# A change to a kernel

A Trainium2 kernel in Tile. Each change is traced through the code before it is run; then its result is given, and at the end why.

## The inputs

From the reference program:

~~~python
D_MODEL = 1024
BATCH = 1
SEQ = 1024
DEPTH = 2
SSD_HEAD_DIM = 64
SSD_WIDTH = D_MODEL
SSD_HEADS = SSD_WIDTH // SSD_HEAD_DIM
SSD_GROUPS = 4
SSD_STATE = 128
SSD_CONV = 4
SSD_CHUNK = 128
SSD_CONV_CH = SSD_WIDTH + 2 * SSD_GROUPS * SSD_STATE
DA_QK_DIM = 64
DA_V_DIM = 128
DA_HEADS = D_MODEL // DA_V_DIM
DA_QK_WIDTH = DA_HEADS * 2 * DA_QK_DIM
DA_WIDTH = DA_HEADS * DA_V_DIM
Q_BLOCK = 128
REL_BUCKETS = 32
REL_MAX_DIST = 128
EVEN_SPLITS = (SSD_WIDTH, SSD_CONV_CH, SSD_HEADS, DA_QK_WIDTH, DA_QK_WIDTH, DA_WIDTH, DA_WIDTH)
EVEN_IN = sum(EVEN_SPLITS)
EVEN_MIX = SSD_WIDTH + DA_WIDTH
HG_HEAD_DIM = 128
HG_WIDTH = 2 * D_MODEL
HG_HEADS = HG_WIDTH // HG_HEAD_DIM
HG_CHUNK = 16
ODD_IN = 4 * HG_WIDTH
N_EVEN = (DEPTH + 1) // 2
N_ODD = DEPTH // 2
EPS = 1e-6
kernel_name = "ssd_diffattn_hgrn2_hybrid"
_first_inputs = setup_inputs
_narrow_inputs = setup_inputs
~~~

The reference program's inputs, by name, type and shape:

~~~text
x: float32 [1, 1024, 1024]
norm_w: float32 [2, 1024]
final_norm_w: float32 [1024]
rel_bias: float32 [32, 8]
even_w_in: float32 [1, 1024, 7184]
even_w_out: float32 [1, 2048, 1024]
conv_w: float32 [1, 4, 2048]
conv_b: float32 [1, 2048]
dt_bias: float32 [1, 16]
A_log: float32 [1, 16]
D_skip: float32 [1, 16]
ssd_norm_w: float32 [1, 1024]
lambda_q1: float32 [1, 64]
lambda_k1: float32 [1, 64]
lambda_q2: float32 [1, 64]
lambda_k2: float32 [1, 64]
subln_w: float32 [1, 128]
odd_w_in: float32 [1, 1024, 8192]
odd_w_out: float32 [1, 2048, 1024]
hgrn_lower_bounds: float32 [2, 2048]
hgrn_norm_w: float32 [1, 128]
~~~

## The kernel

This version passes the check below. Parts that the changes do not touch are left out, as marked.

~~~python
import math
from contextlib import ExitStack
import numpy as np
import concourse.bass as bass
import concourse.tile as tile
from concourse import mybir
from concourse._compat import with_exitstack
F32 = mybir.dt.float32
F32R = mybir.dt.float32r
U8 = mybir.dt.uint8
AF = mybir.ActivationFunctionType
ALU = mybir.AluOpType
PSUM = bass.MemoryType.PSUM
DRAM = bass.MemoryType.DRAM
P = 128
L = 1024
D = 1024
NT = L // P
KT = D // P
EPS = 1e-6
NEG = -1.0e30
WB = 256
# ... lines 23 to 25 left out
LAM_INIT = 0.8 - 0.6 * math.exp(-0.3 * 0)
def host_consts():
# ... lines 28 to 42 left out
    for h, lo, hi in ((1, 0, 1), (2, 0, 2), (4, 2, 4), (4, 0, 2), (8, 0, 8), (16, 8, 16), (16, 0, 8)):
# ... lines 44 to 46 left out
        reg.append(np.tile((s // (2 * h) == t // (2 * h)) & (o >= lo) & (o < hi), (1, NT)))
    c["lvmask"] = np.concatenate(reg, axis=1).astype(np.float32)
    c["dgmask"] = np.tile(s == np.arange(32)[None, :], (1, NT)).astype(np.float32)
    return c
SLOTS = {
# ... lines 52 to 56 left out
BANKS = {"pj": (1, 2), "s1": (1, 2), "big": (2, 2)}
def bc(ap, shape):
    return ap.broadcast_to(shape)
class Net:
    def __init__(self, ctx, tc, a):
        self.tc, self.nc, self.a = tc, tc.nc, a
        nc = self.nc
        self.const = ctx.enter_context(tc.tile_pool(name="const", bufs=1))
        self.dram = ctx.enter_context(tc.tile_pool(name="dram", bufs=1, space=DRAM))
        self.sb = ctx.enter_context(tc.tile_pool(name="sb", bufs=1))
        self.sm = ctx.enter_context(tc.tile_pool(name="sm", bufs=4))
        self.pp = ctx.enter_context(tc.tile_pool(name="pp", bufs=1, space=PSUM))
        self.wspecs, self.wtiles, self.wpos = [], {}, 0
        self.mhalf = self.const.tile([P, 16], F32, name="mhalf")
        nc.gpsimd.memset(self.mhalf, -0.5)
        self.ident = self.const.tile([P, P], F32, name="ident")
        nc.sync.dma_start(self.ident, a["ident"])
    def t(self, tag, shape, dt=F32):
        assert int(np.prod(shape[1:])) * (1 if dt == U8 else 4) <= SLOTS[tag][0], (tag, shape)
        return self.sb.tile(list(shape), dt, name=tag, tag=tag, bufs=SLOTS[tag][1])
    def ps(self, tag, shape=None):
        n, b = BANKS[tag]
        return self.pp.tile(shape or [P, n * 512], F32, name=tag, tag=tag, bufs=b)
    def _wprep(self, i):
        if i >= len(self.wspecs) or i in self.wtiles:
            return
        nc = self.nc
        src, row0, cols = self.wspecs[i]
        wid = sum(n for _, n in cols)
        kt = KT * WB // wid
        hi = self.t("w_hi", [P, kt, wid], F32R)
        lo = self.t("w_lo", [P, kt, wid], F32R)
        for q in range(2):
            raw = self.t("w_raw", [P, kt // 2, wid])
            k0 = q * (kt // 2)
            o = 0
            for c0, n in cols:
                nc.sync.dma_start(
                    raw[:, :, o:o + n],
                    src[row0 + k0 * P:row0 + (k0 + kt // 2) * P, c0:c0 + n].rearrange(
                        "(k p) n -> p k n", p=P))
                o += n
            hq, lq = hi[:, k0:k0 + kt // 2, :], lo[:, k0:k0 + kt // 2, :]
            nc.scalar.copy(hq, raw)
            nc.vector.tensor_tensor(lq, raw, hq.bitcast(F32), op=ALU.subtract)
        self.wtiles[i] = (hi, lo)
    def wnext(self):
        i = self.wpos
        self.wpos += 1
        self._wprep(i)
        self._wprep(i + 1)
        return self.wtiles[i]
    def rstd(self, dst, ss, scale, eps):
        nc = self.nc
        n = ss.shape[-1]
        t = self.sm.tile([P, 16], F32, name="rs_t", bufs=2)
        nc.vector.tensor_scalar(t[:, :n], ss, scale, eps, op0=ALU.mult, op1=ALU.add)
        nc.gpsimd.tensor_tensor(dst, t[:, :n], self.mhalf[:, :n], op=ALU.pow)
    def alloc_u(self):
        return ([self.t("u", [P, L], F32R) for _ in range(KT)],
                [self.t("u", [P, L], F32R) for _ in range(KT)])
    def u_block(self, u, k, hf, blocks, wcol):
        nc = self.nc
        pt = self.ps("s1")
        for j in range(4):
            nc.tensor.transpose(out=pt[:, j * P:(j + 1) * P], in_=blocks[j], identity=self.ident)
        sl = slice(hf * 512, hf * 512 + 512)
        nc.scalar.activation(u[0][k][:, sl], pt, AF.Identity, scale=wcol)
        nc.vector.scalar_tensor_tensor(u[1][k][:, sl], pt, wcol, u[0][k][:, sl].bitcast(F32),
                                       op0=ALU.mult, op1=ALU.subtract)
    def mm_cm(self, out, w, mt, u, hf):
        nc = self.nc
        (wh, wl), (uh, ul) = w, u
        sl = slice(hf * 512, hf * 512 + 512)
        ms = slice(mt * P, mt * P + P)
        n = 0
        for k in range(KT):
            for ww, uu in ((wh, uh), (wh, ul), (wl, uh)):
                nc.tensor.matmul(out, lhsT=ww[:, k, ms], rhs=uu[k][:, sl],
                                 start=(n == 0), stop=(n == 3 * KT - 1))
                n += 1
    def mm_tm(self, out, w, uh, ul):
        nc = self.nc
        wh, wl = w
        kt = len(uh)
        for k in range(kt):
            for j, (uu, ww) in enumerate(((uh, wh), (uh, wl), (ul, wh))):
                nc.tensor.matmul(out, lhsT=uu[k], rhs=ww[:, k, :],
                                 start=(k == 0 and j == 0), stop=(k == kt - 1 and j == 2))
# ... lines 146 to 152 left out
                pj = self.ps("pj")
# ... lines 154 to 159 left out
    def proj_gate(self, u, tags):
# ... lines 161 to 163 left out
        for mt in range(2):
# ... lines 165 to 167 left out
                pj = self.ps("pj")
# ... lines 169 to 171 left out
        return gs
    def silu2(self, out, pj, view=lambda z: z):
        nc = self.nc
        th = self.t("th", [P, 512])
        nc.scalar.activation(th, pj, AF.Tanh, scale=0.5)
        nc.vector.scalar_tensor_tensor(out, view(th), 1.0, view(pj), op0=ALU.add, op1=ALU.mult)
def setup_rows(S):
    nc, a, const = S.nc, S.a, S.const
    S.triu = const.tile([P, P], F32, name="triu")
    nc.sync.dma_start(S.triu, a["triu"])
    S.ones = const.tile([P, P], F32, name="ones")
# ... lines 183 to 190 left out
    rows = S.t("wT", [P, 2, P])
    o, at = 0, {}
    for name, ap, k in plan:
        nc.sync.dma_start(rows[o:o + k, 0, :], ap)
        at[name] = slice(o, o + k)
# ... lines 196 to 200 left out
    cols = const.tile([P, n], F32, name="cols")
    nc.vector.tensor_copy(cols, pt[:, :n])
    S.norm_c = cols[:, at["norm_w"]]
    S.ssdw = cols[:, at["ssd_norm_w"]]
    S.cols, S.at = cols, at
    S.convw = const.tile([P, 4, 16], F32, name="convw")
    nc.vector.tensor_scalar(S.convw.rearrange("p w k -> p (w k)"), pt[:, P:P + 64], 0.5, None,
                            op0=ALU.mult)
    S.convb = const.tile([P, 16], F32, name="convb")
    nc.vector.tensor_scalar(S.convb, cols[:, at["conv_b"]], 0.5, None, op0=ALU.mult)
def setup_rest(S):
    nc, a, const = S.nc, S.a, S.const
    cols, at = S.cols, S.at
    S.dcol = const.tile([P, 8], F32, name="dcol")
    for hh in range(2):
        nc.gpsimd.dma_start(S.dcol[64 * hh:64 * hh + 64], bc(a["D_skip"][:, hh::2], [64, 8]))
    S.subw = const.tile([P, 1], F32, name="subw")
    nc.vector.tensor_scalar(S.subw, cols[:, at["subln_w"]], 0.5 * (1.0 - LAM_INIT), None, op0=ALU.mult)
    S.hgw = const.tile([P, 1], F32, name="hgw")
# ... lines 220 to 224 left out
    nc.vector.tensor_tensor(t[:, 0], b0, b1, op=ALU.max)
    nc.vector.tensor_tensor(t[:, 1], b0, t[:, 0], op=ALU.subtract)
    nc.vector.tensor_tensor(t[:, 2], b1, t[:, 0], op=ALU.subtract)
    nc.scalar.activation(t[:, 1:3], t[:, 1:3], AF.Exp)
    nc.vector.tensor_tensor(t[:, 3], t[:, 1], t[:, 2], op=ALU.add)
# ... lines 230 to 232 left out
    nc.vector.tensor_tensor(t[:, 5], t[:, 1], t[:, 2], op=ALU.add)
    nc.vector.tensor_tensor(t[:, 5], t[:, 5], t[:, 1], op=ALU.subtract)
    S.fB = const.tile([P, 16], F32, name="fB")
    S.fA = const.tile([P, 16], F32, name="fA")
    S.fN = const.tile([P, 16], F32, name="fN")
# ... lines 238 to 241 left out
    for i, nm in enumerate(("lambda_q1", "lambda_k1", "lambda_q2", "lambda_k2")):
        nc.gpsimd.dma_start(lq[:, i, :], bc(a[nm], [P, 64]))
    ls = pk[:, 512:514]
    for i in range(2):
# ... lines 246 to 249 left out
    S.nlam = const.tile([P, 1], F32, name="nlam")
    nc.vector.tensor_tensor(S.nlam, ls[:, 1:2], ls[:, 0:1], op=ALU.subtract)
    nc.vector.tensor_scalar(S.nlam, S.nlam, -LAM_INIT, None, op0=ALU.add)
    S.far = const.tile([P, 8], F32, name="far")
    nc.gpsimd.dma_start(S.far, bc(a["rel_bias"][31:32, :], [P, 8]))
    S.tz_d = S.dram.tile([8, P * 384], F32, name="tz_d")
    relb = S.t("G", [33, 8])
    nc.gpsimd.memset(relb[32:33], 1.0)
    nc.gpsimd.dma_start(relb[0:32], a["rel_bias"])
    oh = S.t("G", [33, 384])
    nc.gpsimd.dma_start(oh, a["onehot"])
    pe = S.ps("s1")
    nc.tensor.matmul(pe[:8, :384], lhsT=relb, rhs=oh, start=True, stop=True)
    es = S.t("o", [8, 384])
    nc.scalar.copy(es, pe[:8, :384])
    nc.gpsimd.dma_start(S.tz_d.rearrange("h (p w) -> h p w", w=384), bc(es.unsqueeze(1), [8, P, 384]))
def softplus(S, out, x, ax, e, s, s2):
    nc = S.nc
# ... lines 268 to 274 left out
    K = 9
# ... lines 276 to 280 left out
def dt_stage(S, u):
    nc, a, const = S.nc, S.a, S.const
    raw = S.t("junk", [P, KT, 16])
    nc.sync.dma_start(raw, a["even_w_in"][0, :, DT0:DT0 + 16].rearrange("(k p) n -> p k n", p=P))
    w2 = S.t("cm", [P, KT, 32], F32R)
    nc.scalar.copy(w2[:, :, 0:16], raw)
    nc.vector.tensor_tensor(w2[:, :, 16:32], raw, w2[:, :, 0:16].bitcast(F32), op=ALU.subtract)
    uh, ul = u
    dsb = S.t("wT", [32, L])
    for hf in range(2):
        pd = S.ps("s1")
        n = 0
        for k in range(KT):
            for uu in (uh, ul):
                nc.tensor.matmul(pd[:32], lhsT=w2[:, k, :], rhs=uu[k][:, hf * 512:hf * 512 + 512],
                                 start=(n == 0), stop=(n == 2 * KT - 1))
                n += 1
        nc.scalar.copy(dsb[:, hf * 512:hf * 512 + 512], pd[:32])
    pt = S.ps("s1")
    for c in range(NT):
        nc.tensor.transpose(out=pt[:, c * 32:c * 32 + 32], in_=dsb[:, c * P:c * P + P],
                            identity=S.ident[:32, :32])
    ptv = pt[:, :256].rearrange("p (c n) -> p c n", n=32)
# ... lines 304 to 309 left out
    xf, avf = pk[:, 0], pk[:, 5]
    v3 = lambda z: z.rearrange("p (c h) -> p c h", h=16)
    x, av = v3(xf), v3(avf)
    nc.vector.tensor_copy(x, ptv[:, :, 0:16])
    nc.vector.tensor_tensor(x, x, ptv[:, :, 16:32], op=ALU.add)
    nc.vector.tensor_tensor(x, x, bc(dtb.unsqueeze(1), [P, NT, 16]), op=ALU.add)
    S.dt, S.acs, S.tot, S.dec = (z[:, i] for z in [S.t("ph", [P, 2, NT, 16]) for _ in range(2)] for i in range(2))
    softplus(S, S.dt.rearrange("p c h -> p (c h)"), xf, pk[:, 1], pk[:, 2], pk[:, 3], pk[:, 4])
    nc.vector.tensor_tensor(av, S.dt, bc(Ab.unsqueeze(1), [P, NT, 16]), op=ALU.mult)
    pa = S.ps("s1")
    nc.tensor.matmul(pa[:, 0:128], lhsT=S.triu, rhs=avf, start=True, stop=True)
    nc.tensor.matmul(pa[:, 128:256], lhsT=S.ones, rhs=avf, start=True, stop=True)
    nc.vector.tensor_copy(S.acs.rearrange("p c h -> p (c h)"), pa[:, 0:128])
    nc.vector.tensor_copy(S.tot.rearrange("p c h -> p (c h)"), pa[:, 128:256])
    nc.vector.tensor_tensor(S.dec, S.tot, S.acs, op=ALU.subtract)
    nc.scalar.activation(S.dec, S.dec, AF.Exp)
    nc.scalar.activation(S.tot, S.tot, AF.Exp)
    ar = S.t("p1", [16, L])
    for hf in range(2):
        pr = S.ps("s1")
        for j in range(4):
            nc.tensor.matmul(pr[:16, j * P:j * P + P], lhsT=av[:, hf * 4 + j, :], rhs=S.triu,
                             start=True, stop=True)
        nc.vector.tensor_copy(ar[:, hf * 512:hf * 512 + 512], pr[:16])
    S.acs_d = S.dram.tile([16, L], F32, name="acs_d")
    nc.sync.dma_start(S.acs_d, ar)
def ssd_proj(S, u, g):
    nc = S.nc
    def conv(w, cis):
        outs = [S.t("A", [P, L]) for _ in range(2)]
        rps = [S.t("V", [P, L]) for _ in range(2)]
        for hf in range(2):
            for mt in range(2):
                ci = cis[mt]
                pj = S.ps("pj")
                S.mm_cm(pj, w, mt, u, hf)
                sl = slice(hf * 512, hf * 512 + 512)
                nc.scalar.copy(rps[mt][:, sl], pj)
                nc.scalar.activation(outs[mt][:, sl], pj, AF.Identity, bias=S.convb[:, ci:ci + 1],
                                     scale=S.convw[:, 3, ci:ci + 1])
        for mt in range(2):
            cv, rp, ci = outs[mt], rps[mt], cis[mt]
            for k in range(2, -1, -1):
                d = 3 - k
                nc.vector.scalar_tensor_tensor(cv[:, d:], rp[:, :L - d], S.convw[:, k, ci:ci + 1], cv[:, d:],
                                               op0=ALU.mult, op1=ALU.add)
            th = S.t("p1", [P, L])
            nc.scalar.activation(th, cv, AF.Tanh)
            nc.vector.scalar_tensor_tensor(cv, th, 1.0, cv, op0=ALU.add, op1=ALU.mult)
        return outs
    xs = conv(S.wnext(), (2 * g, 2 * g + 1))
    if g == 0:
        dt_stage(S, u)
    Bt, Ct = conv(S.wnext(), (8 + g, 12 + g))
    zg = S.proj_gate(u, "AA")
    return xs, Bt, Ct, zg
def ssd_core(S, g, xs, Bt, Ct, zg, ya):
    nc = S.nc
    hs = slice(4 * g, 4 * g + 4)
    st = None
    pod = None
    for c in range(NT):
        cs = slice(c * P, c * P + P)
        R = S.t("G", [P, 4, P])
        nc.sync.dma_start(R, bc(S.acs_d[hs, cs].unsqueeze(0), [P, 4, P]))
        pt = S.ps("s1")
        nc.tensor.matmul(pt[:, 384:512], lhsT=Bt[:, cs], rhs=Ct[:, cs], start=True, stop=True)
        for b in range(2):
            nc.tensor.transpose(out=pt[:, b * P:b * P + P], in_=xs[b][:, cs], identity=S.ident)
        if c < NT - 1:
            nc.tensor.transpose(out=pt[:, 256:384], in_=Bt[:, cs], identity=S.ident)
        pk = S.t("bt" if c % 3 == 2 else "p0", [P, 1024])
        X = pk[:, 0:256].rearrange("p (h d) -> p h d", d=64)
        Xd = pk[:, 256:512].rearrange("p (h d) -> p h d", d=64)
# ... lines 384 to 388 left out
        for h in range(4):
            nc.vector.tensor_scalar(R[:, h], R[:, h], S.acs[:, c, 4 * g + h:4 * g + h + 1], 0.0,
                                    op0=ALU.subtract, op1=ALU.min)
        nc.scalar.activation(R, R, AF.Exp)
        sc = S.t("wT", [P, 4, P])
        nc.vector.tensor_tensor(sc, R, bc(cb.unsqueeze(1), [P, 4, P]), op=ALU.mult)
        if c % 2 == 0:
            pod = S.ps("big", [P, 2, 2, 256])
        j = (c % 2) * P
        for b in range(2):
            if c > 0:
                nc.tensor.matmul(pod[:, 0, b, j:j + P], lhsT=st[:, 2 * b:2 * b + 2, :], rhs=Ct[:, cs],
                                 start=True, stop=True)
            for hh in range(2):
                nc.tensor.matmul(pod[64 * hh:64 * hh + 64, 1, b, j:j + P], lhsT=X[:, 2 * b + hh],
                                 rhs=sc[:, 2 * b + hh], start=True, stop=True)
        if c < NT - 1:
            nc.gpsimd.tensor_tensor(Xd, X, bc(S.dec[:, c, hs].unsqueeze(2), [P, 4, 64]), op=ALU.mult)
            nc.scalar.copy(Bk, pt[:, 256:384])
            pu = pt[:, 0:256].rearrange("p (h d) -> p h d", d=64)
            nc.tensor.matmul(pu, lhsT=Bk, rhs=Xd, start=True, stop=True)
            if c == 0:
                nc.scalar.copy(sn, pu)
            else:
                nc.vector.tensor_tensor(sn, st, bc(S.tot[:, c, hs].unsqueeze(2), [P, 4, 64]), op=ALU.mult)
                nc.vector.tensor_tensor(sn, sn, pu, op=ALU.add)
            st = sn
        if c % 2 == 1:
            c2 = slice((c - 1) * P, (c + 1) * P)
            ea = S.t("ey", [P, 2, 256])
            for hh in range(2):
                nc.sync.dma_start(ea[64 * hh:64 * hh + 64],
                                  bc(S.acs_d[4 * g + hh:4 * g + 4:2, c2].unsqueeze(0), [64, 2, 256]))
            nc.scalar.activation(ea, ea, AF.Exp)
            t = S.t("o", [P, 2, 256])
            f = P if c == 1 else 0
            nc.vector.tensor_tensor(t[:, :, f:], pod[:, 0, :, f:], ea[:, :, f:], op=ALU.mult)
            nc.vector.tensor_tensor(t[:, :, f:], t[:, :, f:], pod[:, 1, :, f:], op=ALU.add)
            if f:
                nc.vector.tensor_copy(t[:, :, :f], pod[:, 1, :, :f])
            for b in range(2):
                nc.vector.scalar_tensor_tensor(t[:, b], xs[b][:, c2], S.dcol[:, 2 * g + b:2 * g + b + 1],
                                               t[:, b], op0=ALU.mult, op1=ALU.add)
            for b in range(2):
                nc.vector.tensor_tensor(t[:, b], t[:, b], zg[b][:, c2], op=ALU.mult)
            sq = S.t("th", [P, 2, 256])
            nc.scalar.activation(sq, t, AF.Square)
            if g == 0:
                nc.gpsimd.tensor_tensor(S.ysq[:, c2], sq[:, 0], sq[:, 1], op=ALU.add)
            else:
                for b in range(2):
                    nc.gpsimd.tensor_tensor(S.ysq[:, c2], S.ysq[:, c2], sq[:, b], op=ALU.add)
            nc.sync.dma_start(ya[2 * g:2 * g + 2, :, c2].rearrange("b p t -> p b t"), t)
def att_qk(S, u):
    nc = S.nc
    w = S.wnext()
    rows = slice(0, 64), slice(64, 128)
    qs = [S.t("A", [P, L], F32R) for _ in range(2)]
    for hf in range(2):
        sl = slice(hf * 512, hf * 512 + 512)
        pj = S.ps("pj")
        S.mm_cm(pj, w, 0, u, hf)
        for m in range(2):
            q, src = qs[m], pj[rows[m]]
            nc.scalar.activation(q[rows[m], sl], src, AF.Copy, scale=0.125)
            nc.vector.scalar_tensor_tensor(q[rows[1 - m], sl], src, 0.125, q[rows[m], sl].bitcast(F32),
                                           op0=ALU.mult, op1=ALU.subtract)
    kh = S.t("A", [P, L], F32R)
    kbs = [S.t("A", [P, L], F32R) for _ in range(2)]
    for hf in range(2):
        sl = slice(hf * 512, hf * 512 + 512)
        pj = S.ps("pj")
        S.mm_cm(pj, w, 1, u, hf)
        nc.scalar.copy(kh[:, sl], pj)
        for m in range(2):
            nc.vector.tensor_tensor(kbs[m][rows[m], sl], pj[rows[m]], kh[rows[m], sl].bitcast(F32),
                                    op=ALU.subtract)
    for m in range(2):
        nc.gpsimd.dma_start(kbs[m][rows[1 - m]], kh[rows[m]])
    return [(qs[m], kbs[m], qs[m][rows[m]], kh[rows[m]]) for m in range(2)]
def att_core(S, h, qk, V, sg, yb, tail):
    nc = S.nc
    hh = h % 2
    near = S.t("ph" if h % 2 else "cm", [P, 256])
    nc.sync.dma_start(near, S.tz_d[h, 127:127 + P * 383].rearrange("(p w) -> p w", w=383)[:, 0:256])
    def soft(i):
        n = (i + 1) * P
        isl = slice(i * P, i * P + P)
        pp, zz = [], []
        for m in range(2):
            s = S.ps("big")
            f = max(n - 256, 0)
            for k0 in range(0, n, 512):
                kn = min(512, n - k0)
                for j in range(2):
                    q, k = qk[m][2 * j:2 * j + 2]
                    nc.tensor.matmul(s[:, k0:k0 + kn], lhsT=q[:, isl], rhs=k[:, k0:k0 + kn],
                                     start=(j == 0), stop=(j == 1))
            mx = S.sm.tile([P, 1], F32, name="mx")
            p = S.t(f"p{m}", [P, L])
            nc.vector.tensor_tensor_reduce(p[:, f:n], s[:, f:n], near[:, 256 - (n - f):], 1.0, -3.0e38,
                                           op0=ALU.add, op1=ALU.max, accum_out=mx)
            if f:
                mf = S.sm.tile([P, 1], F32, name="mf")
                nc.vector.tensor_tensor_reduce(p[:, :f], s[:, :f], bc(S.far[:, h:h + 1], [P, f]), 1.0, -3.0e38,
                                               op0=ALU.add, op1=ALU.max, accum_out=mf)
                nc.vector.tensor_scalar(mx, mx, mf, -1.0, op0=ALU.max, op1=ALU.mult)
            else:
                nc.vector.tensor_scalar(mx, mx, -1.0, None, op0=ALU.mult)
            z = S.sm.tile([P, 1], F32, name=f"z{m}")
            nc.scalar.activation(p[:, :n], p[:, :n], AF.Exp, bias=mx, accum_out=z)
            pp.append(p)
            zz.append(z)
        r = S.sm.tile([P, 2], F32, name="rr", bufs=8)
        nc.vector.reciprocal(r[:, 0:1], zz[1])
        nc.vector.scalar_tensor_tensor(r[:, 0:1], r[:, 0:1], zz[0], S.nlam, op0=ALU.mult, op1=ALU.mult)
        nc.vector.reciprocal(r[:, 1:2], zz[0])
        nc.vector.scalar_tensor_tensor(pp[0][:, :n], pp[1][:, :n], r[:, 0:1], pp[0][:, :n],
                                       op0=ALU.mult, op1=ALU.add)
        return pp[0], r[:, 1:2]
    def values(i, w, iz, po):
        n = (i + 1) * P
        wT = S.t("wT", [P, L])
        for k0 in range(0, n, 512):
            kn = min(512, n - k0)
            pt = S.ps("s1")
            for j in range(kn // P):
                nc.tensor.transpose(out=pt[:, j * P:j * P + P],
                                    in_=w[:, k0 + j * P:k0 + j * P + P], identity=S.ident)
            nc.scalar.copy(wT[:, k0:k0 + kn], pt[:, :kn])
        for j in range(i + 1):
            nc.tensor.matmul(po[:, i % 4, :], lhsT=wT[:, j * P:j * P + P], rhs=V(j, hh),
                             start=(j == 0), stop=(j == i))
        zis.append(iz)
    def norm(q, po):
        o = S.t("o", [P, 4, P])
        so = S.sm.tile([P, 4], F32, name="so")
        for iq in range(4):
            nc.scalar.activation(o[:, iq], po[:, iq], AF.Copy, scale=zis[iq])
        for iq in range(4):
            jk = S.t("junk", [P, P])
            nc.scalar.activation(jk, o[:, iq], AF.Square, accum_out=so[:, iq:iq + 1])
        ro = S.sm.tile([P, 4], F32, name="ro")
        S.rstd(ro, so, 1.0 / P, EPS)
        nc.vector.tensor_tensor(o, o, bc(ro.unsqueeze(2), [P, 4, P]), op=ALU.mult)
        def tail():
            pt = S.ps("s1")
            for iq in range(4):
                nc.tensor.transpose(out=pt[:, iq * P:iq * P + P], in_=o[:, iq], identity=S.ident)
            sl = slice(q * 512, q * 512 + 512)
            emit_y(S, pt, S.subw, sg[:, sl], yb[:, sl])
        return tail
    zis = []
    po = None
    w = soft(0)
    for i in range(8):
        nxt = soft(i + 1) if i < 7 else None
        if i % 4 == 0:
            po = S.ps("s1", [P, 4, P])
        values(i, *w, po)
        w = nxt
        if i % 4 == 1 and tail is not None:
            tail()
        if i % 4 == 3:
            tail = norm(i // 4, po)
            zis = []
    return tail
def emit_y(S, pt, wcol, gate, dst):
    nc = S.nc
    y = S.t("ey", [P, 512])
    nc.vector.scalar_tensor_tensor(y, pt, wcol, gate, op0=ALU.mult, op1=ALU.mult)
    nc.sync.dma_start(dst, y)
def load_y(S, y_d, wcols, hf, k, tags):
    nc = S.nc
    n = len(tags)
    raw = S.t("w_raw" if n == 2 else (("th", "ey")[k % 2] if hf else "th"), [P, n, 512])
    nc.sync.dma_start(raw, y_d(k, n)[:, :, hf * 512:hf * 512 + 512].rearrange("b p t -> p b t"))
    tiles = []
    for j in range(n):
        y = S.t(tags[j], [P, 2, 512], F32R)
        if wcols is not None and k < KT:
            w = wcols[:, k + j:k + j + 1]
            nc.scalar.activation(y[:, 0], raw[:, j], AF.Identity, scale=w)
            nc.vector.scalar_tensor_tensor(y[:, 1], raw[:, j], w, y[:, 0].bitcast(F32),
                                           op0=ALU.mult, op1=ALU.subtract)
        else:
            nc.scalar.copy(y[:, 0], raw[:, j])
            nc.vector.tensor_tensor(y[:, 1], raw[:, j], y[:, 0].bitcast(F32), op=ALU.subtract)
        tiles.append(y)
    return tiles
def out_proj(S, y_d, wcols, x_d, x1_tags, rs_a, finish):
    nc = S.nc
    load = lambda hf, k, *tags: load_y(S, y_d, wcols, hf, k, tags)
    y = [[], []]
    part = lambda kq, hf, t: [[z[:, i, t * P:t * P + P] for z in y[hf][4 * kq:4 * kq + 4]] for i in range(2)]
    for hf in range(2):
        for k in range(0, KT, 2):
            y[hf] += load(hf, k, "u", "u")
    x1s = {}
    tags = iter(x1_tags)
    for kq in range(2):
        for n in range(2):
            w = S.wnext()
            for hf in range(2):
                for t2 in range(2):
                    if kq == 0:
                        x1 = x1s[hf, n, t2] = S.t(next(tags), [P, 2, 512])
                        r0 = hf * 512 + t2 * 256
                        nc.sync.dma_start(x1, x_d[r0:r0 + 256, n * 512:n * 512 + 512].rearrange(
                            "(t p) n -> p t n", p=P))
                    x1 = x1s[hf, n, t2]
                    for t in range(2):
                        pa = S.ps("pj")
                        S.mm_tm(pa, w, *part(kq, hf, 2 * t2 + t))
                        if rs_a is None:
                            nc.vector.tensor_tensor(x1[:, t], pa, x1[:, t], op=ALU.add)
                        else:
                            tok = hf * 4 + 2 * t2 + t
                            nc.vector.scalar_tensor_tensor(x1[:, t], pa, rs_a[:, tok:tok + 1], x1[:, t],
                                                           op0=ALU.mult, op1=ALU.add)
            if kq == 1 and n == 0:
                for k in range(KT, KT + 6, 2):
                    y[0] += load(0, k, "A", "A")
    for k in range(KT + 6, KT + 8):
        y[0] += load(0, k, "u")
    for k in range(8):
        y[1] += load(1, KT + k, ("V", "V", "G", "G", "p0", "p0", "p1", "wT")[k])
    for n in range(2):
        w = S.wnext()
        for hf in range(2):
            for t2 in range(2):
                pb = S.ps("big", [P, 2, 512])
                for t in range(2):
                    S.mm_tm(pb[:, t], w, *part(2, hf, 2 * t2 + t))
                x1 = x1s[hf, n, t2]
                nc.vector.tensor_tensor(x1, pb, x1, op=ALU.add)
    ws = [S.wnext(), S.wnext()]
    for hf in range(2):
        ss = S.sm.tile([P, 4, 2], F32, name="ss4", bufs=2)
        rows = [x1s[hf, n, t2] for n in range(2) for t2 in range(2)]
        rss = []
        for n in range(2):
            for t in range(4):
                pa = S.ps("pj")
                S.mm_tm(pa, ws[n], *part(3, hf, t))
                xr = x1s[hf, n, t // 2][:, t % 2]
                nc.vector.tensor_tensor(xr, pa, xr, op=ALU.add)
                jk = S.t("th", [P, 512])
                nc.scalar.activation(jk, xr, AF.Square, accum_out=ss[:, t, n:n + 1])
                if n == 1:
                    sr = S.sm.tile([P, 1], F32, name="sr")
                    nc.vector.tensor_tensor(sr, ss[:, t, 0:1], ss[:, t, 1:2], op=ALU.add)
                    rs = S.sm.tile([P, 1], F32, name="rs")
                    S.rstd(rs, sr, 1.0 / D, EPS)
                    rss.append(rs)
                    finish.row(hf, t, [x1s[hf, m, t // 2][:, t % 2] for m in range(2)], rs)
                else:
                    finish.early(xr)
        finish(hf, x1s, rss)
def wspecs(a):
    W, WO = a["even_w_in"][0], a["even_w_out"][0]
    specs = []
    for g in range(4):
        specs += [(W, 0, [(X0 + g * WB, WB)]), (W, 0, [(B0 + g * P, P), (C0 + g * P, P)]),
                  (W, 0, [(Z0 + g * WB, WB)])]
    for h in range(8):
        specs.append((W, 0, [(AQ0 + h * P, P), (AK0 + h * P, P)]))
        if h == 0:
            specs.append((W, 0, [(AV0, WB)]))
        if h % 2 == 0:
            specs.append((W, 0, [(AG0 + h * P, WB)]))
        elif h < 7:
            specs.append((W, 0, [(AV0 + (h + 1) * P, WB)]))
    out = lambda w: [(w, kq * 512, [(n * 512, 512)]) for kq in range(4) for n in range(2)]
    l0 = specs + out(WO)
    W, WO = a["odd_w_in"][0], a["odd_w_out"][0]
    specs = []
    for h in range(16):
        specs.append((W, 0, [(HQ0 + h * P, P), (HF0 + h * P, P)]))
        if h == 0:
            specs.append((W, 0, [(HI0, WB)]))
        if h % 2 == 0:
            specs.append((W, 0, [(HG0 + h * P, WB)]))
        elif h < 15:
            specs.append((W, 0, [(HI0 + (h + 1) * P, WB)]))
    return l0, specs + out(WO)
def norm_first(S, x, wcol):
    nc = S.nc
    u = S.alloc_u()
    for hf in range(2):
        xs = []
        if hf:
            S._wprep(0)
        for j in range(4):
            t = hf * 4 + j
            xt = S.t("A", [P, D])
            nc.sync.dma_start(xt, x[t * P:t * P + P, :])
            jk = S.t("p0", [P, D])
            ss = S.sm.tile([P, 1], F32, name="ss1")
            if j % 2 and hf == 0:
                nc.vector.tensor_tensor_reduce(jk, xt, xt, 1.0, 0.0, op0=ALU.mult, op1=ALU.add, accum_out=ss)
            else:
                nc.scalar.activation(jk, xt, AF.Square, accum_out=ss)
            rs = S.sm.tile([P, 1], F32, name="rs1")
            S.rstd(rs, ss, 1.0 / D, EPS)
            nc.vector.tensor_scalar(xt, xt, rs, None, op0=ALU.mult)
            xs.append(xt)
        if hf == 0:
            setup_rows(S)
            wcol = wcol(S)
        for k in range(KT):
            S.u_block(u, k, hf, [z[:, k * P:k * P + P] for z in xs], wcol[:, k:k + 1])
    return u
def next_norm(S, u, x1_d, wcol):
    nc = S.nc
    def finish(hf, x1s, rs):
        for n in range(2):
            for t2 in range(2):
                r0 = hf * 512 + t2 * 256
                nc.scalar.dma_start(x1_d[r0:r0 + 256, n * 512:n * 512 + 512].rearrange(
                    "(t p) n -> p t n", p=P), x1s[hf, n, t2])
        for cb in range(4):
            if hf == 0:
                xn = [S.t("o", [P, 2, WB]) for _ in range(2)]
            else:
                xn = S.t("G", [P, 4, WB])
                xn = [xn[:, 0:2], xn[:, 2:4]]
            for t in range(4):
                src = x1s[hf, cb // 2, t // 2][:, t % 2, (cb % 2) * WB:(cb % 2) * WB + WB]
                if t % 2:
                    nc.scalar.activation(xn[t // 2][:, t % 2], src, AF.Copy, scale=rs[t])
                else:
                    nc.vector.tensor_scalar(xn[t // 2][:, t % 2], src, rs[t], None, op0=ALU.mult)
            for j in range(2):
                k = 2 * cb + j
                if u[0] is None:
                    u[0], u[1] = S.alloc_u()
                S.u_block(u, k, hf, [xn[t // 2][:, t % 2, j * P:j * P + P] for t in range(4)], wcol[:, k:k + 1])
    finish.early = lambda xr: None
    finish.row = lambda hf, t, x1, rs: None
    return finish
def layer0(S, x, x1_d, u1):
    nc, a = S.nc, S.a
    ya = S.dram.tile([8, P, L], F32, name="ya")
    yb = S.dram.tile([8, P, L], F32, name="yb")
    u = norm_first(S, x, lambda S: S.norm_c[:, 0:8])
    for g in range(4):
        pr = ssd_proj(S, u, g)
# ... lines 737 to 741 left out
    for c in range(NT):
        nc.tensor.matmul(pz[:, c:c + 1], lhsT=S.ysq[:, c * P:c * P + P], rhs=S.ones[:, 0:1],
                         start=True, stop=True)
    rsa = S.const.tile([P, NT], F32, name="rsa")
    S.rstd(rsa, pz[:, 0:NT], 1.0 / D, 4.0 * EPS)
    V = sg = tail = None
    for h in range(8):
        qk = att_qk(S, u)
        if h == 0:
            V = Vn = S.proj_v(u)
        if h % 2 == 0:
            V = Vn
            sg = S.proj_gate(u, (("G", "G"), ("bt", "G"), ("G", "bt"), ("G", "G"))[h // 2])
        elif h < 7:
            Vn = S.proj_v(u)
        tail = att_core(S, h, qk, V, sg[h % 2], yb[h], tail)
    tail()
    out_proj(S, lambda k, n: (ya if k < 8 else yb)[k % 8:k % 8 + n], S.ssdw, x,
             ["V", "V", "bt"] + ["A"] * 5, rsa,
             next_norm(S, u1, x1_d, S.norm_c[:, 8:16]))
def layer1(S, x1_d, u, out):
    nc, a = S.nc, S.a
    yo = S.dram.tile([16, P, L], F32, name="yo")
    dgm = S.t("ph", [P, 256])
    nc.gpsimd.dma_start(dgm, a["dgmask"])
    lvm = S.t("ph", [P, 7 * 32]).bitcast(U8).rearrange("p (l n) -> p l n", l=7)
    for o, n in ((0, 4), (4, 3)):
        lvf = S.t("th", [P, n * P])
        nc.gpsimd.dma_start(lvf, a["lvmask"][:, o * P:(o + n) * P])
        nc.vector.tensor_copy(lvm[:, o:o + n], lvf.rearrange("p (l n) -> p l n", n=P))
    atts = []
    for i in range(2):
        t = S.t("G", [P, NT, P])
        nc.gpsimd.memset(t, 0.0)
        atts.append(t)
    tail = None
    for h in range(16):
        w = S.wnext()
        f, k = (S.t("A", [P, L]) for _ in range(2))
        g1 = []
        for hf in range(2):
            sl = slice(hf * 512, hf * 512 + 512)
            pj = S.ps("pj")
            S.mm_cm(pj, w, 0, u, hf)
            g1.append(S.t("A", [P, 16, 48]))
            S.silu2(g1[hf][:, :, 0:32], pj, lambda z: z.rearrange("p (b t) -> p b t", t=32))
            pj = S.ps("pj")
            S.mm_cm(pj, w, 1, u, hf)
            th = S.t("th", [P, 512])
            nc.scalar.activation(th, pj, AF.Tanh, scale=0.5)
            nc.vector.tensor_scalar(f[:, sl], th, S.fB[:, h:h + 1], S.fA[:, h:h + 1],
                                    op0=ALU.mult, op1=ALU.add)
            nc.gpsimd.tensor_scalar(k[:, sl], th, S.fN[:, h:h + 1], S.fB[:, h:h + 1],
                                    op0=ALU.mult, op1=ALU.add)
        if tail is not None:
            tail()
        if h == 0:
            V = Vn = S.proj_v(u)
        if h % 2 == 0:
            V = Vn
# ... lines 802 to 807 left out
    for i in range(2):
        fw = S.t("o", [P, 512])
        nc.gpsimd.dma_start(fw, bc(a["final_norm_w"][i * 512:i * 512 + 512].unsqueeze(0), [P, 512]))
        fws.append(fw)
    def early(xr):
        nc.vector.tensor_tensor(xr, xr, fws[0], op=ALU.mult)
    def row(hf, t, x1, rs):
        o = S.t("u", [P, D])
        nc.scalar.activation(o[:, 0:512], x1[0], AF.Copy, scale=rs)
        nc.vector.scalar_tensor_tensor(o[:, 512:], x1[1], rs, fws[1], op0=ALU.mult, op1=ALU.mult)
        r0 = hf * 512 + t * P
        nc.sync.dma_start(out[r0:r0 + P, :], o)
    def finish(hf, x1s, rs):
        pass
    finish.early, finish.row = early, row
    out_proj(S, lambda k, n: yo[k:k + n], None, x1_d, ["V", "V"] + ["A"] * 5 + ["bt"], None, finish)
def hgrn_core(S, hd, g1, f, K, V, g2, att, lvm, dgm, yo):
    nc = S.nc
    hh = hd % 2
    Q = S.t("p0", [P, L])
    T = S.t("p1", [P, L])
# ... lines 829 to 832 left out
    def halves(z, h):
        v = z.rearrange("p (n two h) -> p n two h", two=2, h=h)
        return v[:, :, 0, :], v[:, :, 1, :]
    def up_q(h):
        t0, t1 = halves(Ts[h], 1)
        q = halves(Q, h)[1]
        nc.vector.tensor_tensor(q, q, bc(t0, [P, L // (2 * h), h]), op=ALU.mult)
        nc.vector.tensor_tensor(Ts[2 * h].unsqueeze(2), t0, t1, op=ALU.mult)
    def up_k(h):
        k = halves(K, h)[0]
        nc.vector.tensor_tensor(k, k, bc(halves(Ts[h], 1)[1], [P, L // (2 * h), h]), op=ALU.mult)
    def take(dst, h, hf):
        nc.scalar.copy(dst, halves(Q[:, hf * 512:hf * 512 + 512], h)[1])
    def far(g, h, hf):
        t = Ts[h // 2].rearrange("p (n four) -> p n four", four=4)
        n = 512 // (2 * h)
        nc.vector.tensor_tensor(g[:, 2].rearrange("p (n h) -> p n h", h=h),
                                halves(Q[:, hf * 512:hf * 512 + 512], h)[1],
                                bc(t[:, hf * n:hf * n + n, 1:2], [P, n, h]), op=ALU.mult)
    def weights(dst, rhs):
        for c in range(NT):
            for b in range(4):
                blk = c * 4 + b
                nc.tensor.matmul(dst(slice(32 * b, 32 * b + 32), c), lhsT=K[:, blk * 32:blk * 32 + 32],
                                 rhs=rhs(blk // 16, blk % 16), start=True, stop=True)
    big = S.ps("big")
    l1 = big[:, 0:384].rearrange("p (c t) -> p c t", t=48)
    l2 = big[:, 512:896].rearrange("p (r n) -> p r n", n=P)
    for hf in range(2):
        v = lambda z: z[:, hf * 512:hf * 512 + 512].rearrange("p (b t) -> p b t", t=32)
        nc.vector.tensor_tensor(v(Q), g1[hf][:, :, 0:32], v(f), op=ALU.mult)
        nc.scalar.copy(g1[hf][:, :, 32:48], halves(Q[:, hf * 512:hf * 512 + 512], 1)[1].rearrange(
            "p (b t) one -> p b (t one)", t=16))
    weights(lambda ps, c: l1[ps, c], lambda hf, b: g1[hf][:, b])
    up_q(1)
    up_k(1)
    def pair_of_levels(dst, h):
        gs = [S.t("A", [P, 3, 256]) for _ in range(2)]
        for hf in range(2):
            take(gs[hf][:, 0].rearrange("p (n h) -> p n h", h=h), h, hf)
        up_q(h)
        for hf in range(2):
            take(gs[hf][:, 1].rearrange("p (n h) -> p n h", h=2 * h), 2 * h, hf)
            far(gs[hf], 2 * h, hf)
        weights(lambda ps, c: dst[ps, :, c * 16:c * 16 + 16], lambda hf, b: gs[hf][:, :, b * 16:b * 16 + 16])
        up_q(2 * h)
        up_k(h)
        up_k(2 * h)
    pair_of_levels(l2, 2)
    lv2 = S.ps("big")
    l3 = lv2[:, 512:896].rearrange("p (r n) -> p r n", n=P)
    pair_of_levels(l3, 8)
    for c in range(NT):
        for b in range(2):
            s0 = c * P + 64 * b
            nc.tensor.matmul(lv2[64 + 32 * b:96 + 32 * b, c * 32:c * 32 + 32],
                             lhsT=K[:, s0:s0 + 32], rhs=Q[:, s0 + 32:s0 + 64], start=True, stop=True)
    up_q(32)
# ... lines 891 to 903 left out
    for i, h, src in ((1, 2, l2[:, 0]), (2, 4, l2[:, 1]), (3, 4, l2[:, 2]),
                      (4, 8, l3[:, 0]), (5, 16, l3[:, 1]), (6, 16, l3[:, 2])):
# ... lines 906 to 934 left out
    po = S.ps("big", [P, NT, P])
# ... lines 936 to 940 left out
    def tail():
        for q in range(2):
            qs = slice(q * 4, q * 4 + 4)
            so = S.sm.tile([P, 4], F32, name="so")
# ... lines 945 to 947 left out
            ro = S.sm.tile([P, 4], F32, name="ro")
# ... lines 949 to 958 left out
def trunk_kernel(ctx, tc, a, out):
    S = Net(ctx, tc, a)
    w0, w1 = wspecs(a)
    S.wspecs = w0 + w1
    x1_d = S.dram.tile([L, D], F32, name="x1_d")
    u1 = [None, None]
    layer0(S, a["x"][0], x1_d, u1)
    layer1(S, x1_d, u1, out)
_INS = ["x", "norm_w", "final_norm_w", "rel_bias", "even_w_in", "even_w_out", "conv_w", "conv_b", "dt_bias",
        "A_log", "D_skip", "ssd_norm_w", "lambda_q1", "lambda_k1", "lambda_q2", "lambda_k2", "subln_w",
        "odd_w_in", "odd_w_out", "hgrn_lower_bounds", "hgrn_norm_w"]
def kernel(**inputs):
# ... lines 971 to 976 left out
    for name, v in full.items():
        arrays[f"in_{name}"] = v
        args[name] = nc.dram_tensor(f"in_{name}", v.shape, mybir.dt.from_np(v.dtype), kind="ExternalInput").ap()
    out = nc.dram_tensor("out_x", (1, L, D), F32, kind="ExternalOutput").ap()
# ... lines 981 to 985 left out
~~~

## The check

Each version is built for the chip and then run in the instruction-level simulator with its race detector on. The run must end, and the outputs must be finite and agree with the reference within bounds. A version can fail by a data race, a semaphore race, a deadlock, NaN or inf, wrong values, a read of memory that it has not written, or a refusal by the build. The simulator fills memory that was never written with NaN and refuses most reads of bytes that still belong to an earlier tile. Tile gives a tile its slot at its first write; tiles of one tag take their slots in the order in which the code first writes them, while other ready work may be reordered; a deadlock over slots is found when the kernel is built.

## Change 1, to the kernel above

~~~diff
--- before.py
+++ after.py
@@ -443,29 +443,25 @@
     nc = S.nc
     w = S.wnext()
     rows = slice(0, 64), slice(64, 128)
-    qs = [S.t("A", [P, L], F32R) for _ in range(2)]
-    for hf in range(2):
-        sl = slice(hf * 512, hf * 512 + 512)
-        pj = S.ps("pj")
-        S.mm_cm(pj, w, 0, u, hf)
-        for m in range(2):
-            q, src = qs[m], pj[rows[m]]
-            nc.scalar.activation(q[rows[m], sl], src, AF.Copy, scale=0.125)
-            nc.vector.scalar_tensor_tensor(q[rows[1 - m], sl], src, 0.125, q[rows[m], sl].bitcast(F32),
-                                           op0=ALU.mult, op1=ALU.subtract)
-    kh = S.t("A", [P, L], F32R)
-    kbs = [S.t("A", [P, L], F32R) for _ in range(2)]
-    for hf in range(2):
-        sl = slice(hf * 512, hf * 512 + 512)
-        pj = S.ps("pj")
-        S.mm_cm(pj, w, 1, u, hf)
-        nc.scalar.copy(kh[:, sl], pj)
-        for m in range(2):
-            nc.vector.tensor_tensor(kbs[m][rows[m], sl], pj[rows[m]], kh[rows[m], sl].bitcast(F32),
-                                    op=ALU.subtract)
+    out = []
+    for mt, scale in ((0, 0.125), (1, 1.0)):
+        ts = [S.t("A", [P, L], F32R) for _ in range(2)]
+        for hf in range(2):
+            sl = slice(hf * 512, hf * 512 + 512)
+            pj = S.ps("pj")
+            S.mm_cm(pj, w, mt, u, hf)
+            for m in range(2):
+                t, src = ts[m], pj[rows[m]]
+                nc.scalar.activation(t[rows[m], sl], src, AF.Copy, scale=scale)
+                nc.vector.scalar_tensor_tensor(t[rows[1 - m], sl], src, scale, t[rows[m], sl].bitcast(F32),
+                                               op0=ALU.mult, op1=ALU.subtract)
+        out.append(ts)
+    qs, ks = out
+    xs = [S.t("A", [P, L], F32R) for _ in range(2)]
     for m in range(2):
-        nc.gpsimd.dma_start(kbs[m][rows[1 - m]], kh[rows[m]])
-    return [(qs[m], kbs[m], qs[m][rows[m]], kh[rows[m]]) for m in range(2)]
+        for r in range(2):
+            nc.gpsimd.dma_start(xs[m][rows[r]], ks[m][rows[1 - r]])
+    return [(qs[m], (ks[m], xs[m])) for m in range(2)]
 def att_core(S, h, qk, V, sg, yb, tail):
     nc = S.nc
     hh = h % 2
@@ -480,9 +476,9 @@
             f = max(n - 256, 0)
             for k0 in range(0, n, 512):
                 kn = min(512, n - k0)
+                q, ks = qk[m]
                 for j in range(2):
-                    q, k = qk[m][2 * j:2 * j + 2]
-                    nc.tensor.matmul(s[:, k0:k0 + kn], lhsT=q[:, isl], rhs=k[:, k0:k0 + kn],
+                    nc.tensor.matmul(s[:, k0:k0 + kn], lhsT=q[:, isl], rhs=ks[j][:, k0:k0 + kn],
                                      start=(j == 0), stop=(j == 1))
             mx = S.sm.tile([P, 1], F32, name="mx")
             p = S.t(f"p{m}", [P, L])
@@ -579,6 +575,12 @@
 def out_proj(S, y_d, wcols, x_d, x1_tags, rs_a, finish):
     nc = S.nc
     load = lambda hf, k, *tags: load_y(S, y_d, wcols, hf, k, tags)
+    def pair():
+        i = S.wpos
+        S.wpos += 2
+        S._wprep(i)
+        S._wprep(i + 1)
+        return S.wtiles[i], S.wtiles[i + 1]
     y = [[], []]
     part = lambda kq, hf, t: [[z[:, i, t * P:t * P + P] for z in y[hf][4 * kq:4 * kq + 4]] for i in range(2)]
     for hf in range(2):
@@ -586,10 +588,10 @@
             y[hf] += load(hf, k, "u", "u")
     x1s = {}
     tags = iter(x1_tags)
-    for kq in range(2):
-        for n in range(2):
-            w = S.wnext()
-            for hf in range(2):
+    for n in range(2):
+        ws = pair()
+        for hf in range(2):
+            for kq in range(2):
                 for t2 in range(2):
                     if kq == 0:
                         x1 = x1s[hf, n, t2] = S.t(next(tags), [P, 2, 512])
@@ -599,52 +601,56 @@
                     x1 = x1s[hf, n, t2]
                     for t in range(2):
                         pa = S.ps("pj")
-                        S.mm_tm(pa, w, *part(kq, hf, 2 * t2 + t))
+                        S.mm_tm(pa, ws[kq], *part(kq, hf, 2 * t2 + t))
                         if rs_a is None:
                             nc.vector.tensor_tensor(x1[:, t], pa, x1[:, t], op=ALU.add)
                         else:
                             tok = hf * 4 + 2 * t2 + t
                             nc.vector.scalar_tensor_tensor(x1[:, t], pa, rs_a[:, tok:tok + 1], x1[:, t],
                                                            op0=ALU.mult, op1=ALU.add)
-            if kq == 1 and n == 0:
-                for k in range(KT, KT + 6, 2):
-                    y[0] += load(0, k, "A", "A")
-    for k in range(KT + 6, KT + 8):
-        y[0] += load(0, k, "u")
-    for k in range(8):
-        y[1] += load(1, KT + k, ("V", "V", "G", "G", "p0", "p0", "p1", "wT")[k])
-    for n in range(2):
-        w = S.wnext()
+                if hf:
+                    S._wprep(S.wpos + kq)
+            if n == 1:
+                for k in range(KT + 4 * hf, KT + 4 * hf + 4, 2):
+                    y[0] += load(0, k, *(("A", "A") if k < KT + 6 else ("u", "u")))
+    tags1 = "V", "V", "G", "G", "p0", "p0", "p1", "wT"
+    for kq in (2, 3):
+        ws = pair()
         for hf in range(2):
-            for t2 in range(2):
-                pb = S.ps("big", [P, 2, 512])
-                for t in range(2):
-                    S.mm_tm(pb[:, t], w, *part(2, hf, 2 * t2 + t))
-                x1 = x1s[hf, n, t2]
-                nc.vector.tensor_tensor(x1, pb, x1, op=ALU.add)
-    ws = [S.wnext(), S.wnext()]
-    for hf in range(2):
-        ss = S.sm.tile([P, 4, 2], F32, name="ss4", bufs=2)
-        rows = [x1s[hf, n, t2] for n in range(2) for t2 in range(2)]
-        rss = []
-        for n in range(2):
-            for t in range(4):
-                pa = S.ps("pj")
-                S.mm_tm(pa, ws[n], *part(3, hf, t))
-                xr = x1s[hf, n, t // 2][:, t % 2]
-                nc.vector.tensor_tensor(xr, pa, xr, op=ALU.add)
-                jk = S.t("th", [P, 512])
-                nc.scalar.activation(jk, xr, AF.Square, accum_out=ss[:, t, n:n + 1])
-                if n == 1:
-                    sr = S.sm.tile([P, 1], F32, name="sr")
-                    nc.vector.tensor_tensor(sr, ss[:, t, 0:1], ss[:, t, 1:2], op=ALU.add)
-                    rs = S.sm.tile([P, 1], F32, name="rs")
-                    S.rstd(rs, sr, 1.0 / D, EPS)
-                    rss.append(rs)
-                    finish.row(hf, t, [x1s[hf, m, t // 2][:, t % 2] for m in range(2)], rs)
-                else:
-                    finish.early(xr)
-        finish(hf, x1s, rss)
+            ss = S.sm.tile([P, 4, 2], F32, name="ss4", bufs=2)
+            rss = []
+            for n in range(2):
+                if hf == 0:
+                    for k in range(4 * (kq - 2) + 2 * n, 4 * (kq - 2) + 2 * n + 2):
+                        y[1] += load(1, KT + k, tags1[k])
+                for t2 in range(2):
+                    x1 = x1s[hf, n, t2]
+                    if kq == 2:
+                        pb = S.ps("big", [P, 2, 512])
+                        for t in range(2):
+                            S.mm_tm(pb[:, t], ws[n], *part(2, hf, 2 * t2 + t))
+                        nc.vector.tensor_tensor(x1, pb, x1, op=ALU.add)
+                        continue
+                    for t in (2 * t2, 2 * t2 + 1):
+                        pa = S.ps("pj")
+                        S.mm_tm(pa, ws[n], *part(3, hf, t))
+                        xr = x1[:, t % 2]
+                        nc.vector.tensor_tensor(xr, pa, xr, op=ALU.add)
+                        jk = S.t("th", [P, 512])
+                        nc.scalar.activation(jk, xr, AF.Square, accum_out=ss[:, t, n:n + 1])
+                        if n == 0:
+                            finish.early(xr)
+                            continue
+                        sr = S.sm.tile([P, 1], F32, name="sr")
+                        nc.vector.tensor_tensor(sr, ss[:, t, 0:1], ss[:, t, 1:2], op=ALU.add)
+                        rs = S.sm.tile([P, 1], F32, name="rs")
+                        S.rstd(rs, sr, 1.0 / D, EPS)
+                        rss.append(rs)
+                        finish.row(hf, t, [x1s[hf, m, t2][:, t % 2] for m in range(2)], rs)
+                if hf == 1:
+                    S._wprep(S.wpos + n)
+            if kq == 3:
+                finish(hf, x1s, rss)
 def wspecs(a):
     W, WO = a["even_w_in"][0], a["even_w_out"][0]
     specs = []
@@ -659,7 +665,8 @@
             specs.append((W, 0, [(AG0 + h * P, WB)]))
         elif h < 7:
             specs.append((W, 0, [(AV0 + (h + 1) * P, WB)]))
-    out = lambda w: [(w, kq * 512, [(n * 512, 512)]) for kq in range(4) for n in range(2)]
+    out = lambda w: [(w, kq * 512, [(n * 512, 512)])
+                     for kq, n in ((0, 0), (1, 0), (0, 1), (1, 1), (2, 0), (2, 1), (3, 0), (3, 1))]
     l0 = specs + out(WO)
     W, WO = a["odd_w_in"][0], a["odd_w_out"][0]
     specs = []
~~~

### Trace

1. Hunks in order.
- `att_qk`: one loop over `mt` builds `qs` and `ks` as hi/lo halves; `xs` is a row-swapped copy by four GpSimd DMAs. Tag `A` goes from 5 to 6 tiles, with PSUM `pj`.
- `soft`: both score matmuls take the full 128-row `q` against `ks[j]`, PSUM `big`.
- `pair()`: advances `wpos` by 2 and prepares two weights (`w_hi`, `w_lo`, `w_raw`).
- First `out_proj` loop: order becomes n, hf, kq; prefetch after hf 1; `y[0]` loads 8 to 15 move (`A`, `u`, `w_raw`).
- Second loop: kq 2 and 3 merge; `y[1]` loads are spread out; `ss4` is declared four times per call instead of twice.
- `wspecs`: order of the eight output weights changes.
The `SLOTS` counts, `proj_v` and `proj_gate` are left out.

2. Do the scores still hold the hi/lo product? For m=0, `q` has qh in rows 0:64 and ql in rows 64:128. `ks[0]` has kh in 0:64 and kl in 64:128. `dma_start(xs[m][rows[r]], ks[m][rows[1 - r]])` with r=0 puts kl in 0:64, and r=1 puts kh in 64:128. Matmul j=0 gives qh·kh + ql·kl, and j=1 gives qh·kl + ql·kh. For m=1 the halves mirror and give the same four terms. The old sum lacked only ql·kl. `mt` 0 selects the AQ columns with scale 0.125 and `mt` 1 the AK columns with 1.0.

3. Is every byte written before it is read? The activation writes `rows[m]` and the vector op writes `rows[1 - m]`, for both `hf`, so each `ks[m]` is full over 128 × 1024. The two DMAs cover both halves of `xs[m]`. Tile tracks the read-after-write edges from those writers to the DMA and from the DMA to the matmul.

4. Are the operands legal? `scalar_tensor_tensor` reads `src` from PSUM and one SBUF tensor, so it has one PSUM input and no pair of SBUF inputs in different quadrants. The Trainium skill, "DMA: Bandwidth & Descriptors", states that a float32r destination always casts and that a cast must be issued from GpSimd; these DMAs are `nc.gpsimd`, SBUF to SBUF. ScalarE and VectorE both read the `pj` bank, and Tile serializes two engines on one bank of a tile. In `s`, k0=0 and k0=512 fall in separate banks, each with `start=(j == 0)`, and both matmuls now write with 128 contraction rows.

5. Do six `A` tiles fit? The passing `out_proj` holds five `A` x1 tiles and `y[0][8:12]` in `A` together during kq 2, so the tag has at least 9 slots. Six fit. The next head's six wait only on the previous head's score matmuls, which need no new `A` tile.

6. Weight indexing, with base b. The first `pair()` returns (0,0),(1,0), used as `ws[kq]` at n=0. The second returns (0,1),(1,1) at n=1. The third returns (2,0),(2,1), used as `ws[n]` at kq 2, and the fourth (3,0),(3,1). Each matches the new list. `wpos` ends at b+8, as eight `wnext` calls left it.

7. Can a prefetch wait on a weight still in use? At n=0, hf=1, `S._wprep(S.wpos + kq)` with kq=0 follows the last `mm_tm` on `ws[0]`, and kq=1 follows the last on `ws[1]`. In the second loop `if hf == 1: S._wprep(S.wpos + n)` follows the last use of `ws[n]`. At most two weights are needed together, and the passing `ws = [S.wnext(), S.wnext()]` needs two across both `hf`. After kq 3 in layer 0 the prefetch is layer 1's first two weights; in layer 1 `i >= len(self.wspecs)` returns. On entry, b+1 waits for the last in-projection weight, whose readers precede `out_proj` in the code.

8. `y[0]` loads. At n=1, hf=0 gives k=8,10 into `A`; hf=1 gives k=12 into `A` and k=14 into `("u","u")`. The list order is 8 to 15, so `part(2,0,·)` and `part(3,0,·)` get the right tiles. `y_d(14, 2)` is `yb[6:8]` or `yo[14:16]`, in range, and `k < KT` is false, so no `wcols` scaling applies. The `u` slots of `y[0][0:8]` are released after n=1, hf=0, kq=1, which precedes the k=14 load. The x1 tiles for (hf 1, n 1) now take `A` after four y tiles: 3 + 4 + 2 = 9 in layer 0, within step 5's bound. The k=12 load comes later in the code and cannot take their slots.

9. x1 order and sums. `next(tags)` runs at kq 0 in the order (n0,hf0), (n0,hf1), (n1,hf0), (n1,hf1), the old order, eight tags in all. Each x1 is loaded by DMA, then receives kq 0, 1, 2, 3 once each. `rs_a[:, tok]` scales kq 0 and 1 only, the `ya` channels.

10. `y[1]` loads. kq=2, hf=0: n=0 gives k=0,1 (`V`,`V`) and n=1 gives k=2,3 (`G`,`G`), so `y[1][8:12]` exists when hf=1 calls `part(2,1,·)`. kq=3, hf=0 gives k=4,5 (`p0`,`p0`), 6 (`p1`) and 7 (`wT`) before `part(3,1,·)`. The raw tiles alternate `th` and `ey` and are freed by the split into tiles whose tags have no other live user in this function beyond the two `V` x1 tiles, which the old code also had to hold during kq 2. A `jk` in `th` therefore waits only on a split that can finish. `finish(1)` takes `G` after kq 2 has released both y tiles.

11. Norm tail. At kq=3, n=0 writes `ss[:, t, 0:1]` for t=0..3 and then calls `finish.early(xr)`, whose in-place write is ordered after the Square by Tile's write-after-read edge. n=1 writes column 1, and `sr` reads both written columns. `t2` equals `t // 2`, so `finish.row` gets the same rows, and `rss` fills in order 0..3, four tiles in a pool of `bufs=4`. `finish(0)` calls `alloc_u`; the last old `u` holders, `y[0][14:16]`, are finished at kq 3, hf 0.

12. The two `ss` tiles declared at kq 2 are never written or read, because of `continue`. A slot is given at the first write, so they take none, and the two kq 3 tiles fit `bufs=2`. The Trainium skill does not say whether the builder objects to an untouched tile, so this stays a small doubt with no printed line against it.

13. No tag gains slots or a larger shape, so space is unchanged. The values, coverage and slot orders all close on printed lines. The riskiest new access is the matmul read of `xs[m]`, closed by `for r in range(2)` writing both row halves from a fully written `ks[m]`. The remaining doubts are a build complaint over the unused `ss4` tiles and, below it, a slot cycle through counts that are left out. The forecast is a pass.

Verdict before the run: it passes the check (chance of passing: 84 in 100).

### Result

The version passed the check.

## Why change 1 passed

A near version deadlocked:

~~~text
DeadlockException: Deadlock detected!
Tile w_raw_9177 (needed by I-9178, InstDMACopy from kernel.py::561) is waiting for a slot of tag 'w_raw' (without tag= or offset=, a tile's tag is its name) of pool 'sb' (bufs=2); all of that tag's slots are held by w_raw_9053, w_raw_9057.
Tile w_hi_9051 (needed by I-9055, InstTensorCopy from kernel.py::100) is waiting for a slot of tag 'w_hi' (without tag= or offset=, a tile's tag is its name) of pool 'sb' (bufs=2); all of that tag's slots are held by w_hi_8799, w_hi_9041.
[cut]
~~~

From that version to this one:

~~~diff
--- before.py
+++ after.py
@@ -576,4 +576,10 @@
     nc = S.nc
     load = lambda hf, k, *tags: load_y(S, y_d, wcols, hf, k, tags)
+    def pair():
+        i = S.wpos
+        S.wpos += 2
+        S._wprep(i)
+        S._wprep(i + 1)
+        return S.wtiles[i], S.wtiles[i + 1]
     y = [[], []]
     part = lambda kq, hf, t: [[z[:, i, t * P:t * P + P] for z in y[hf][4 * kq:4 * kq + 4]] for i in range(2)]
@@ -584,5 +590,5 @@
     tags = iter(x1_tags)
     for n in range(2):
-        ws = [S.wnext(), S.wnext()]
+        ws = pair()
         for hf in range(2):
             for kq in range(2):
@@ -610,5 +616,5 @@
     tags1 = "V", "V", "G", "G", "p0", "p0", "p1", "wT"
     for kq in (2, 3):
-        ws = [S.wnext(), S.wnext()]
+        ws = pair()
         for hf in range(2):
             ss = S.sm.tile([P, 4, 2], F32, name="ss4", bufs=2)
~~~

The fragile place is the weight prefetch in `out_proj`. The message gives `bufs=2` for `w_hi` and `w_raw`, and `load_y` also takes `w_raw` for two-tag loads. The deciding rule is Tile's slot rule: a slot comes at first write, in code order within a tag.

In the near version, the second `S.wnext()` runs `self._wprep(i + 1)` for a third weight while both `ws` are live. `w_hi_9051` waits on `w_hi_8799` and `w_hi_9041`, and its raws, likely `w_raw_9053` and `w_raw_9057`, cannot be consumed. `w_raw_9177`, likely the k=8 load after n=1, hf=0, gets no slot. The message is cut; the cycle likely closes through tag `A`. The hf=1 `x1` tiles follow those y tiles in `A`, so only two `pj` groups of four can run, and `ws[0]` is never released.

`pair()` prepares only `i` and `i + 1`. The next weight comes from `if hf: S._wprep(S.wpos + kq)`, after the last `mm_tm` on `ws[kq]`, so it waits only on earlier code.

The original kernel also has `ws = [S.wnext(), S.wnext()]`, but every `load` preceded it in the code, so no matmul on `ws` depended on a `w_raw` slot claimed after the third weight's.

The trace in hindsight. The forecast was right. Step 7 decided it: each prefetch follows the last use of the weight it replaces. Step 1 listed `w_raw` for both the weights and the `y[0]` loads, but no later step followed that sharing, which is where the near version stalled, and step 13 named `xs[m]` as the riskiest access instead. Steps 5, 8 and 10 inferred slot counts from the passing code because `SLOTS` is left out; the message confirms two slots for `w_hi` and `w_raw`, not the count for `A`. The pass settles both open doubts: the build accepts the untouched `ss4` tiles, and no slot cycle forms. A chip run: not run.

To carry over. When a loop is reordered so that two weights of a two-slot tag stay live together, check that any prefetch of a third is written after the last reader of one of them. Also list the other users of its staging tag that stand between the prefetch and that reader.
